# A change to a kernel

A Trainium2 kernel in raw Bass. Each change is traced through the code before it is run; then its result is given, and at the end why.

## The inputs

From the reference program:

~~~python
D_MODEL = 1024
BATCH = 1
SEQ = 512
DEPTH = 1
DEC_BATCH = 8
DEC_SEQ = 16
PAST_LEN = 256
CHUNK = 64
N_MEM = 256
H_A = 8
HD_A = 128
H_KV = 2
H_IDX = 16
D_IDX = 64
TOPK_MAX = 256
Q_BLOCK = 128
H_G = 4
DK_G = 128
DV_G = 256
GATE_RANK = 16
GATE_TEMP = 16.0
H_M = 4
HD_M = 256
N_GROUPS = 4
E_PER_GROUP = 8
N_EXPERTS = N_GROUPS * E_PER_GROUP
D_EXPERT = 256
TOP_E = 2
MOE_BLOCK = 128
N_BRANCH = 3
EPS = 1e-6
NEG_INF = -1e30
SPLITS = (H_A * HD_A, H_KV * HD_A, H_KV * HD_A,
          H_IDX * D_IDX, D_IDX, H_IDX,
          H_G * DK_G, H_G * DK_G, H_G * DV_G,
          GATE_RANK, H_G * DV_G,
          H_M * HD_M,
          N_BRANCH * D_MODEL)
D_IN = sum(SPLITS)
kernel_name = 'hybrid_stream_dsa_gla_hmoe'
_drawn_inputs = setup_inputs
def setup_inputs(seed: int = 0) -> dict:
    key = jax.random.key(seed)
    ks = iter(jax.random.split(key, 48))
    nrm = lambda shape, scale=1.0: jax.random.normal(next(ks), shape, jnp.float32) * scale
    gain = lambda shape: 1.0 + 0.1 * nrm(shape)
    D = D_MODEL
    return {
        'x_prompt': nrm((BATCH, SEQ, D)),
        'x_sample': nrm((DEC_BATCH, DEC_SEQ, D)),
        'mem_prompt': nrm((BATCH, N_MEM, D)),
        'cache_k': nrm((DEPTH, DEC_BATCH, PAST_LEN, H_KV, HD_A)),
        'cache_v': nrm((DEPTH, DEC_BATCH, PAST_LEN, H_KV, HD_A)),
        'cache_idx_k': nrm((DEPTH, DEC_BATCH, PAST_LEN, D_IDX)),
        'state_gla': nrm((DEPTH, DEC_BATCH, H_G, DK_G, DV_G)),
        'cache_mem_k': nrm((DEPTH, DEC_BATCH, N_MEM, H_M, HD_M)),
        'cache_mem_v': nrm((DEPTH, DEC_BATCH, N_MEM, H_M, HD_M)),
        'attn_norm_g': gain((DEPTH, D)),
        'w_in': nrm((DEPTH, D, D_IN), D ** -0.5),
        'q_norm_g': gain((DEPTH, HD_A)),
        'k_norm_g': gain((DEPTH, HD_A)),
        'idx_k_norm_g': gain((DEPTH, D_IDX)),
        'w_gla_gate_up': nrm((DEPTH, GATE_RANK, H_G * DK_G), GATE_RANK ** -0.5),
        'b_gla_gate_up': nrm((DEPTH, H_G * DK_G), 0.1),
        'gla_out_norm_g': gain((DEPTH, DV_G)),
        'mem_norm_g': gain((DEPTH, D)),
        'w_mem_kv': nrm((DEPTH, D, 2 * H_M * HD_M), D ** -0.5),
        'mem_q_norm_g': gain((DEPTH, HD_M)),
        'mem_k_norm_g': gain((DEPTH, HD_M)),
        'w_branch_a': nrm((DEPTH, H_A * HD_A, D), (H_A * HD_A) ** -0.5),
        'w_branch_g': nrm((DEPTH, H_G * DV_G, D), (H_G * DV_G) ** -0.5),
        'w_branch_m': nrm((DEPTH, H_M * HD_M, D), (H_M * HD_M) ** -0.5),
        'w_out': nrm((DEPTH, D, D), D ** -0.5),
        'ffn_norm_g': gain((DEPTH, D)),
        'w_group_router': nrm((DEPTH, D, N_GROUPS), D ** -0.5),
        'b_group_router': nrm((DEPTH, N_GROUPS), 0.01),
        'w_expert_router': nrm((DEPTH, D, N_EXPERTS), D ** -0.5),
        'b_expert_router': nrm((DEPTH, N_EXPERTS), 0.01),
        'w_exp_gate': nrm((DEPTH, N_EXPERTS, D, D_EXPERT), D ** -0.5),
        'w_exp_up': nrm((DEPTH, N_EXPERTS, D, D_EXPERT), D ** -0.5),
        'w_exp_down': nrm((DEPTH, N_EXPERTS, D_EXPERT, D), D_EXPERT ** -0.5),
    }
def setup_inputs(seed=0):
    import zlib
    import numpy as np
    out = dict(_drawn_inputs(seed))
    spreads = {}
    factors = {}
    for name, (base, spread) in spreads.items():
        noise = np.random.default_rng([zlib.crc32(name.encode()), seed]).standard_normal(out[name].shape)
        drawn = base * np.exp(spread * noise) if base else spread * noise
        out[name] = __import__('jax').numpy.asarray(drawn.astype(out[name].dtype))
    for name, factor in factors.items():
        out[name] = (out[name] * factor).astype(out[name].dtype)
    return out
~~~

## The kernel

This version passes the check below. Parts that the changes do not touch are left out, as marked.

~~~python
from contextlib import ExitStack
import concourse.bass as bass
from concourse import mybir
F32 = mybir.dt.float32
I32 = mybir.dt.int32
U32 = mybir.dt.uint32
ALU = mybir.AluOpType
ACT = mybir.ActivationFunctionType
AX_X = mybir.AxisListType.X
P = 128
BANK = 512
CHUNK = 64
EPS = 1e-6
NEG = -1e30
TAKEN = -3e38
GATE_TEMP = 16.0
TOPK_MAX = 256
def build(nc, a, o):
    _, TP, D = a["x_prompt"].shape
    B, TB, _ = a["x_sample"].shape
    TS = B * TB
    PAST = a["cache_k"].shape[2]
    KV, HD = a["cache_k"].shape[3:]
    DI = a["cache_idx_k"].shape[3]
    M, HM, HDM = a["cache_mem_k"].shape[2:]
    HG, DK, DV = a["state_gla"].shape[2:]
    RANK = a["w_gla_gate_up"].shape[1]
    HA = a["w_branch_a"].shape[1] // HD
    NG = a["w_group_router"].shape[2]
    NE, _, DF = a["w_exp_gate"].shape[1:]
    EPG = NE // NG
    D_IN = a["w_in"].shape[2]
    HI = (D_IN - (HA + 2 * KV) * HD - DI - 2 * HG * DK - 2 * HG * DV - RANK - HM * HDM - 3 * D) // (DI + 1)
    KD = D // P
    T = TP + TS
    NTP = TP // P
    NT = T // P
    NM = M // P
    TOPK_P = min(TOPK_MAX, TP // 4)
    TOPK_S = min(TOPK_MAX, (PAST + TB) // 4)
    GQ = HA // KV
    PB = PAST // P
    KS = PAST + TS
# ... lines 44 to 47 left out
    (C_QA, C_KA, C_VA, C_QI, C_KI, C_WI, C_QG, C_KG, C_VG, C_LR, C_GO, C_QM, C_GB) = offs
# ... lines 49 to 55 left out
    w_in = a["w_in"][0].rearrange("(k p) c -> p k c", p=P)
    w_mem = a["w_mem_kv"][0].rearrange("(k p) c -> p k c", p=P)
    w_out = a["w_out"][0].rearrange("(k p) c -> p k c", p=P)
    w_br = [a["w_branch_" + n][0].rearrange("(k p) c -> p k c", p=P) for n in "gma"]
# ... lines 60 to 65 left out
    with ExitStack() as ctx:
# ... lines 67 to 70 left out
        HTW, MGW, RGW, TWW = KD * (T + M), KD * T, 2 * KD * BANK, 4 * KD * P
# ... lines 72 to 75 left out
        hT = bulk[:, 0:HTW].rearrange("p (k t) -> p k t", k=KD)
        region_m = bulk[:, HTW:HTW + MGW]
        merged = region_m.rearrange("p (k t) -> p k t", k=KD)
        region_r = bulk[:, HTW + MGW:HTW + MGW + RGW]
        ring = [region_r[:, s * KD * BANK:(s + 1) * KD * BANK].rearrange("p (k c) -> p k c", k=KD) for s in range(2)]
        region_t = bulk[:, HTW + MGW + RGW:]
        tw = [region_t[:, s * KD * P:(s + 1) * KD * P].rearrange("p (k c) -> p k c", k=KD) for s in range(4)]
# ... lines 83 to 86 left out
        arena = sb("arena", 80 * 256)
        def cut(region, kib, words):
            w0 = int(kib * 256)
            return region[:, w0:w0 + words]
        work_w = [(t + 1) * P for t in range(NTP)] + [KS]
        work_all = sb("work_all", sum(work_w))
        work = [work_all[:, sum(work_w[:t]):sum(work_w[:t + 1])] for t in range(NT)]
        mix = sb("mix", 4 * T)
        sg = [mix[:, q * T:(q + 1) * T] for q in range(2)]
        prod = [mix[:, (2 + q) * T:(3 + q) * T] for q in range(2)]
# ... lines 97 to 99 left out
        ident, cum_p, suf_p, cum_s, suf_s, before, ones, other, tri = (cst[:, n * P:(n + 1) * P] for n in range(9))
# ... lines 101 to 124 left out
        ps = [ctx.enter_context(nc.psum_tensor(f"ps{n}", [P, BANK], F32)) for n in range(8)]
# ... lines 126 to 139 left out
        goT = cut(arena, 20, KD * T).rearrange("p (k t) -> p k t", k=KD)
# ... lines 141 to 152 left out
        state_s = [cut((region_r, region_t)[b % 2], 4 * (b // 2), HG * DV).rearrange("p (h v) -> p h v", h=HG) for b in range(B)]
        kdm = [la[:, NTP, :], mix[:, 2 * HG * DV:2 * HG * DV + BANK]]
        on = mix[:, HG * DV:2 * HG * DV]
        mv = cut(arena, 0, NM * D).rearrange("p (m c) -> p m c", m=NM)
        mkT = cut(arena, 8, KD * M).rearrange("p (k m) -> p k m", k=KD)
        qmT = cut(arena, 16, KD * T).rearrange("p (k t) -> p k t", k=KD)
        pmT = cut(arena, 36, NM * HM * TP).rearrange("p (m h t) -> p m h t", m=NM, h=HM)
        mkn = cut(arena, 56, NM * D).rearrange("p (m c) -> p m c", m=NM)
        zq = cut(arena, 52, 2 * KD * TS).rearrange("p (e x y t) -> p e x y t", e=2, x=KD, y=B // 2)
        pm = [cut(arena, 60, HM * M), mix[:, 0:HM * M]]
        om_s = mix[:, HM * M:2 * HM * M]
        kmT = [cut(region_r, 16 + 8 * n, KD * M).rearrange("p (k m) -> p k m", k=KD) for n in range(2)]
        kvb = [x.rearrange("p (m c) -> p m c", m=NM) for x in (cut(arena, 64, NM * D), cut(arena, 72, NM * D),
                                                               cut(region_r, 0, NM * D), cut(region_r, 8, NM * D))]
        vlate = [x.rearrange("p (m c) -> p m c", m=NM) for x in (cut(arena, 8, NM * D), cut(region_r, 16, NM * D),
                                                                 cut(region_r, 24, NM * D))]
        qaT = cut(arena, 0, KD * T).rearrange("p (k t) -> p k t", k=KD)
        kT = cut(arena, 20, KV * T).rearrange("p (k t) -> p k t", k=KV)
        va = cut(arena, 25, NT * KV * HD).rearrange("p (t c) -> p t c", t=NT)
        kn = cut(arena, 30, NT * KV * HD).rearrange("p (t c) -> p t c", t=NT)
        kc = cut(arena, 35, B * PB * KV * HD).rearrange("p (b s c) -> p b s c", b=B, s=PB)
        kcT = cut(arena, 51, B * KV * PAST).rearrange("p (b k s) -> p b k s", b=B, k=KV)
        paT = [cut(arena, 51 + 8 * n, 4 * BANK).rearrange("p (s h t) -> p s h t", s=4, h=GQ) for n in range(2)]
# ... lines 176 to 182 stand in the diff
        h2T = cut(arena, 60, KD * T).rearrange("p (k t) -> p k t", k=KD)
        g_ffn = tw[0].rearrange("p k c -> p (k c)")
        NR = NG + NE
        w_rt = tw[1].rearrange("p k c -> p (k c)")[:, 0:KD * NR].rearrange("p (k c) -> p k c", k=KD)
        b_rt = tw[2].rearrange("p k c -> p (k c)")[:, 0:NR]
        rti = sb("rti", 64, I32)
# ... lines 189 to 216 left out
        tw_in = [sem(f"tw_in{s}") for s in range(4)]
# ... lines 218 to 225 left out
        t_full = [sem(f"t_full{s}") for s in range(4)]
# ... lines 227 to 232 left out
        n_full, n_free_act = sem("n_full"), sem("n_free_act")
        sq_ok, qn_ok, qT_full, qT_ok, kv_ok = (sem(n) for n in ("sq_ok", "qn_ok", "qT_full", "qT_ok", "kv_ok"))
# ... lines 235 to 246 left out
        sg_ok = [sem(f"sg_ok{q}") for q in range(2)]
        m_prod = [sem(f"m_prod{q}") for q in range(2)]
        merged_ok = sem("merged_ok")
# ... lines 250 to 262 left out
        lg_full, lg_ok, pr_ok, prn_ok, prT_full, prT_ok, oa_full, oa_ok = (
            sem(n) for n in ("lg_full", "lg_ok", "pr_ok", "prn_ok", "prT_full", "prT_ok", "oa_full", "oa_ok"))
# ... lines 265 to 290 left out
        index = {kind: [n for n, it in enumerate(items) if it[0] == kind] for kind in ("vg", "mk", "mv", "qm", "kv", "qa", "out")}
        normed = [n for n, it in enumerate(items) if it[0] in NORMED]
        by_act = [n for n, it in enumerate(items) if it[0] in ("vg", "mv")]
# ... lines 294 to 297 left out
        def item_out(n):
            if n in normed:
                return qn_ok, normed.index(n) + 1
            if n in by_act:
                return n_free_act, by_act.index(n) + 1
            return x1_ok, index["out"].index(n) + 1
        def normed_before(kind):
            return normed.index(index[kind][-1]) + 1
        U_QI, U_QK, U_GO, U_MERGE = 1, 3, 5, [7, 11, 15]
        rows_in, ROWS_IN = tw_in[0:3], 16 * (U_MERGE[2] + 3)
# ... lines 308 to 310 left out
            if 4 <= b < 7:
                return vlate[b - 4], vlate_in[b - 4], 16
            return (kvb[0], kvb_in[0], 16 * 4) if b == 7 else (kvb[b], kvb_in[b], 16 * 3)
        def k_group(n):
            return (kmA_ok, n // 2 + 1) if n % 2 == 0 else (kmD_ok, KMD + n // 2 + 1)
# ... lines 316 to 321 stand in the diff
            return [(e, 2 * pp + q, 2 * hp + j) for j in range(2) for q in range(2)]
        def oT_bank(n):
            return {NT - 2: (6, 7), NT - 1: (0, 2)}.get(n, (0, 1))
        def o_part(n, h):
            return ps[3 + (2 * n + h // 2 + 2) % 3][:, (h % 2) * DV:(h % 2 + 1) * DV]
        block = ctx.enter_context(nc.Block())
        @block.sync
        def _(sp):
# ... lines 330 to 333 left out
            sp.dma_start(wsm[:, :, 0:DI + HI], w_in[:, :, C_KI:C_KI + DI + HI]).then_inc(wsm_in, 16)
            sp.dma_start(wsm[:, :, DI + HI:], w_in[:, :, C_LR:C_LR + RANK]).then_inc(wsm_in, 16)
            def narrow_job(col, u):
                with sp.Fori(0, 2) as i:
                    for s in range(4):
                        at = sp.snap(i * (4 * P) + (col + s * P))
                        sp.wait_ge(t_full[s], i + u)
                        sp.dma_start(tw[s], w_in[:, :, bass.ds(at, P)]).then_inc(tw_in[s], 16)
            def merge_job(br, u):
                with sp.Fori(0, 4) as i:
                    for q in range(2):
                        sp.wait_ge(t_full[2 * q + 1], i + u)
                        sp.dma_start(tw[2 * q + 1], w_br[br][:, :, bass.ds(i * (2 * P) + q * P, P)]).then_inc(tw_in[2 * q + 1], 16)
                        sp.wait_ge(t_full[2 * q], i + u)
                        sp.dma_start(tw[2 * q], w_in[:, :, bass.ds(i * (2 * P) + (C_GB + BR_GATE[br] * D + q * P), P)])\
                          .then_inc(tw_in[2 * q], 16)
            def wide_fill(f):
                if f >= 2:
                    sp.wait_ge(n_full, last_item[f - 2] + 1)
                src, col = fills[f]
                sp.dma_start(ring[f % 2], src[:, :, col:col + BANK]).then_inc(ring_in[f % 2], 16)
            narrow_job(C_QI, U_QI)
            wide_fill(0)
            wide_fill(1)
# ... lines 358 to 364 left out
            sp.wait_ge(st_out[1], 16 * B // 2)
            merge_job(0, U_MERGE[0])
            sp.wait_ge(st_out[0], 16 * B // 2)
            for f in range(2, 8):
                wide_fill(f)
# ... lines 370 to 378 stand in the diff
            sp.dma_start(w_rt[:, :, 0:NG], a["w_group_router"][0].rearrange("(p k) g -> p k g", p=P)).then_inc(rtw_in, 16)
            sp.dma_start(w_rt[:, :, NG:NR], a["w_expert_router"][0].rearrange("(p k) g -> p k g", p=P)).then_inc(rtw_in, 16)
            sp.dma_start(b_rt[:, 0:NG], a["b_group_router"].partition_broadcast(P)).then_inc(rtw_in, 16)
            sp.dma_start(b_rt[:, NG:NR], a["b_expert_router"].partition_broadcast(P)).then_inc(rtw_in, 16)
            def load_gate_up(e):
# ... lines 384 to 424 left out
        def _(pe):
            mm, tr = nc.tensor.matmul, nc.tensor.transpose
            for s in range(4):
                pe.sem_inc(t_full[s], 1)
# ... lines 429 to 441 left out
            for t in range(NT):
                if t >= 2:
                    pe.wait_ge(kid_ok, t - 1)
                for k in range(KD):
                    last = mm(ps[2 + t % 2][:, 0:DI + HI], hT[:, k, t * P:(t + 1) * P], wsm[:, k, 0:DI + HI],
                              start=k == 0, stop=k == KD - 1)
                last.then_inc(kiw_full, 1)
            for k in range(KD):
                mm(ps[4][0:RANK, 0:TP], wsm[:, k, DI + HI:], hT[:, k, 0:TP], start=k == 0, stop=k == KD - 1)
            for k in range(KD):
                last = mm(ps[5][0:RANK, 0:TS], wsm[:, k, DI + HI:], hT[:, k, TP:T], start=k == 0, stop=k == KD - 1)
            last.then_inc(glr_full, 1)
            pe.wait_ge(kid_ok, NT)
            for t in range(NT):
                last = tr(ps[6 + t // 4][:, (t % 4) * P:(t % 4 + 1) * P], kid[:, t, :], ident)
            last.then_inc(kidT_full, 1)
            def narrow_job(u):
                with pe.Fori(0, 2) as i:
                    for s in range(4):
                        b = 2 * (s % 2)
                        pe.wait_ge(tw_in[s], i * 16 + u * 16)
                        if s >= 2:
                            pe.wait_ge(t_free[s - 2], i + (u + 1))
                        else:
                            pe.wait_ge(t_free[s + 2], i + u)
                        for k in range(KD):
                            mm(ps[b][:, 0:TP], tw[s][:, k, :], hT[:, k, 0:TP], start=k == 0, stop=k == KD - 1)
# ... lines 469 to 475 stand in the diff
                    for k in range(KD):
                        mm(ps[4 * q + 1][:, 0:TP], tw[2 * q][:, k, :], hT[:, k, 0:TP], start=k == 0, stop=k == KD - 1)
                        last = mm(ps[4 * q + 3][:, 0:TS], tw[2 * q][:, k, :], hT[:, k, TP:T],
                                  start=k == 0, stop=k == KD - 1)
                    last.then_inc(t_full[2 * q], 1)
                    if type(i) is int and q == 0:
                        if before_branch is not None:
                            before_branch()
                        pe.wait_ge(*ready)
                    pe.wait_ge(tw_in[2 * q + 1], i * 16 + u * 16)
                    for k in range(KD):
                        mm(ps[4 * q][:, 0:TP], tw[2 * q + 1][:, k, :], src[:, k, 0:TP], start=k == 0, stop=k == KD - 1)
                        last = mm(ps[4 * q + 2][:, 0:TS], tw[2 * q + 1][:, k, :], src[:, k, TP:T],
                                  start=k == 0, stop=k == KD - 1)
                    last.then_inc(t_full[2 * q + 1], 1)
                for q in range(2):
                    block_step(0, q)
# ... lines 493 to 498 stand in the diff
                src = {"mk": mkn[:, t % NM, c * BANK:(c + 1) * BANK], "kv": kn[:, t, :]}.get(kind, qn[j % 2])
                pe.wait_ge(qn_ok, j + 1)
                if j >= 2:
                    pe.wait_ge(qT_ok, j - 1)
                for k in range(KV if kind == "kv" else 4):
                    last = tr(ps[6 + j % 2][:, k * P:(k + 1) * P], src[:, k * P:(k + 1) * P], ident)
                last.then_inc(qT_full, 1)
            def project(kinds, hooks={}, before_last=None):
                lag = None
                for n, (kind, f, t, c) in enumerate(items):
                    if kind not in kinds:
                        continue
                    if n in hooks:
                        hooks[n]()
                    lhs, tok = (merged, t * P) if kind == "out" else (hT, t * P + T * (kind in ("mk", "mv")))
                    if f != items[n - 1][1] or n == 0:
                        pe.wait_ge(ring_in[f % 2], 16 * (f // 2 + 1))
                    if n >= 2:
                        pe.wait_ge(*item_out(n - 2))
                    for k in range(KD):
                        last = mm(ps[4 + n % 2][:, :], lhs[:, k, tok:tok + P], ring[f % 2][:, k, :],
                                  start=k == 0, stop=k == KD - 1)
                    last.then_inc(n_full, 1)
                    if lag is not None:
                        item_transposes(lag)
                    lag = n if n in normed else None
                if lag is not None and before_last is not None:
                    before_last()
                if lag is not None:
                    item_transposes(lag)
# ... lines 529 to 673 left out
            pe.wait_ge(n_free_act, len(index["vg"]))
# ... lines 675 to 692 left out
            for q in range(2):
                pe.wait_ge(m_prod[q], 4 + 1)
# ... lines 695 to 720 left out
            def cache_logits(b):
# ... lines 722 to 724 left out
                if b == 0:
                    pe.wait_ge(qT_ok, normed_before("qm"))
# ... lines 727 to 747 left out
            pe.wait_ge(qT_ok, normed_before("qm") - 4)
            pe.wait_ge(qn_ok, normed_before("qm"))
            pe.wait_ge(n_free_act, len(by_act))
# ... lines 751 to 764 left out
            for x in range(KD):
                last = tr(ps[6 + x // 4][:, (x % 4) * P:(x % 4 + 1) * P], pm[0][:, x * P:(x + 1) * P], ident)
# ... lines 767 to 773 left out
                mem_values(n)
            pe.wait_ge(os_ok, OS + 2)
            for x in range(KD):
                last = tr(ps[6 + x // 4][:, (x % 4) * P:(x % 4 + 1) * P], om_s[:, x * P:(x + 1) * P], ident)
            last.then_inc(osT_full, 1)
            pe.wait_ge(om_ok, KD)
# ... lines 780 to 789 stand in the diff
                    for s in range(PB):
                        last = tr(ps[b % 2][:, (k * PB + s) * P:(k * PB + s + 1) * P], kc[:, b, s, k * P:(k + 1) * P], ident)
                last.then_inc(kcT_full, 1)
            pe.wait_ge(kcT_ok, B)
# ... lines 794 to 800 stand in the diff
                    last.then_inc(lsT_full, 1)
            pe.wait_ge(lsT_ok, KV * PB)
            pe.wait_ge(vc_in, 16 * B)
            def attend_transposes(n):
                j, h = n // HA, n % HA
# ... lines 806 to 815 stand in the diff
                    return
# ... lines 817 to 825 stand in the diff
                        last = mm(dst[:, :], va[:, s, k * P:(k + 1) * P], pT[:, s, :, :], start=s == 0, stop=s == nb - 1)
                else:
                    mm(dst[:, :], va[:, NTP, k * P:(k + 1) * P], pT[:, PB, :, :], start=True, stop=False)
                    out = dst[:, :].rearrange("p (h t) -> p h t", h=GQ)
                    for b in range(B):
                        for s in range(PB):
                            last = mm(out[:, :, b * TB:(b + 1) * TB], kc[:, b, s, k * P:(k + 1) * P],
                                      pT[:, s, :, b * TB:(b + 1) * TB], start=False, stop=(b, s) == (B - 1, PB - 1))
                last.then_inc(oa_full, 1)
            n = 0
# ... lines 836 to 844 stand in the diff
                        for s in range(PB):
# ... lines 846 to 861 stand in the diff
            project(("out",))
            n = 0
            for t in range(NT):
                pe.wait_ge(h2_ok, t + 1)
                for h in range(2):
                    if n >= 2:
                        pe.wait_ge(h2T_ok, n - 1)
                    for k in range(4):
                        last = tr(ps[n % 2][:, k * P:(k + 1) * P], h2[:, t, (4 * h + k) * P:(4 * h + k + 1) * P], ident)
# ... lines 871 to 965 left out
        def _(act):
# ... lines 967 to 975 left out
            for n in range(2 * (NT + NM)):
                act.wait_ge(xT_full, n + 1)
                t, h = n // 2, n % 2
                go(hT[:, 4 * h:4 * h + 4, t * P:(t + 1) * P], ps[n % 2][:, :].rearrange("p (k t) -> p k t", k=4),
                   ACT.Copy).then_inc(hT_ok, 1)
# ... lines 981 to 987 left out
            go(glrT[0:RANK, 0:TP], ps[4][0:RANK, 0:TP], ACT.Copy)
            go(glrT[0:RANK, TP:T], ps[5][0:RANK, 0:TS], ACT.Copy).then_inc(glr_ok, 1)
            act.wait_ge(kidT_full, 1)
            go(kiT[:, 0:TP], ps[6][:, :], ACT.Copy)
            go(kiT[:, TP:T], ps[7][:, 0:TS], ACT.Copy).then_inc(kiT_ok, 1)
            def narrow_out(dst, func, u):
                with act.Fori(0, 2) as i:
                    for s in range(4):
                        b = 2 * (s % 2)
                        act.wait_ge(t_full[s], i + (u + 1))
                        go(dst[:, bass.ds(i * 4 + s, 1), 0:TP], ps[b][:, 0:TP].unsqueeze(1), func)
                        go(dst[:, bass.ds(i * 4 + s, 1), TP:T], ps[b + 1][:, 0:TS].unsqueeze(1), func).then_inc(t_free[s], 1)
            def gates(u, m):
                with act.Fori(0, 4) as i:
                    for q in range(2):
                        act.wait_ge(m_prod[q], i + (4 * m + 1))
# ... lines 1004 to 1009 stand in the diff
                act.wait_ge(qT_full, j + 1)
                src = ps[6 + j % 2][:, :].rearrange("p (k t) -> p k t", t=P)
                tok = slice(t * P, (t + 1) * P)
                if kind == "mk":
                    last = go(mkT[:, 4 * c:4 * c + 4, tok], src, ACT.Copy)
                elif kind == "kv":
                    last = go(kT[:, :, tok], src[:, 0:KV, :], ACT.Copy)
                elif kind == "qa":
                    last = go(qaT[:, 4 * c:4 * c + 4, tok], src, ACT.Copy, scale=gcol_q)
                elif t < NTP:
                    for d in range(2):
                        last = go(qmT[:, 4 * c + d:4 * c + 4:2, tok], src[:, d::2, :], ACT.Copy, scale=gcol_qm[:, d:d + 1])
                else:
                    act.wait_ge(zq_ok, ZQ + 1)
                    for d in range(2):
                        for e in range(2):
                            half = slice(e * TB, (e + 1) * TB)
                            last = go(zq[:, e, 4 * c + d:4 * c + 4:2, :, half],
                                      src[:, d::2, :].rearrange("p k (y t) -> p k y t", t=2 * TB)[:, :, :, half],
                                      ACT.Copy, scale=gcol_qm[:, d:d + 1])
                last.then_inc(qT_ok, 1)
            def project_out(kinds, hooks={}, before_last=None):
                lag = None
                for n, (kind, f, t, c) in enumerate(items):
# ... lines 1034 to 1038 left out
                    src = ps[4 + n % 2]
                    if n in by_act:
                        dst = (vg if kind == "vg" else mv)[:, t, c * BANK:(c + 1) * BANK]
                        go(dst, src[:, :], ACT.Copy).then_inc(n_free_act, 1)
                    else:
                        j = normed.index(n)
                        if j >= 2:
                            act.wait_ge(qn_ok, j - 1)
# ... lines 1047 to 1049 left out
                        go(sq[j % 2][:, 0:w], src[:, 0:w], ACT.Square).then_inc(sq_ok, 1)
# ... lines 1051 to 1067 left out
            for g in range(4):
                act.wait_ge(ciT_full, g + 1)
                go(ciT[:, 2 * g:2 * g + 2, :], ps[g % 2][:, :].rearrange("p (b s) -> p b s", b=2), ACT.Copy).then_inc(ciT_ok, 1)
            for g in range(4):
                act.wait_ge(ciT_full, 4 + g + 1)
                go(wB[:, 4 * g:4 * g + 4, :], ps[2 + g % 2][:, :].rearrange("p (h t) -> p h t", h=4), ACT.Copy).then_inc(ciT_ok, 1)
# ... lines 1074 to 1076 left out
            go(zabs, zabs, ACT.Exp, scale=-1.0).then_inc(act_step, 1)
            act.wait_ge(act_step, 1)
            go(zabs, zabs, ACT.Ln, bias=1.0).then_inc(act_step, 1)
            def decayed(n):
# ... lines 1081 to 1088 left out
                go(enb, ps[0][:, :].rearrange("p (h t) -> p h t", h=HG), ACT.Exp, scale=-1.0).then_inc(eb_ok, 1)
                act.wait_ge(suf_full, n + 1)
                go(kdf, ps[1][:, :].rearrange("p (h t) -> p h t", h=HG), ACT.Exp).then_inc(kdf_ok, 1)
# ... lines 1092 to 1120 left out
            for q in range(2):
                act.wait_ge(m_prod[q], 4 + 1)
            def cache_transposed(b):
                if b >= 2:
                    act.wait_ge(lms_full, LMS + b - 1)
                for g in (0, 2):
                    n = 4 * b + g
                    act.wait_ge(kmT_full, n + 1)
                    go(kmT[b % 2][:, 2 * g:2 * g + 2, :], ps[n % 2][:, :].rearrange("p (k m) -> p k m", k=2), ACT.Copy)                        .then_inc(kmA_ok, 1)
# ... lines 1130 to 1144 left out
            def mem_valued(n):
                act.wait_ge(om_full, n + 1)
                go(qmT[:, n, 0:TP], ps[om_bank[n % 4]][:, :], ACT.Copy).then_inc(om_ok, 1)
# ... lines 1148 to 1158 left out
            for e in range(2):
                half = slice(e * TB, (e + 1) * TB)
                last = go(zq[:, e, 0:4, :, half], ps[6][:, :].rearrange("p (x y t) -> p x y t", x=4, t=2 * TB)[:, :, :, half], ACT.Copy)
# ... lines 1162 to 1165 left out
            go(om_s[:, 0:BANK], ps[2][:, :], ACT.Copy).then_inc(os_ok, 1)
# ... lines 1167 to 1169 left out
            for d in range(2):
                last = go(qmT[:, d::2, TP:TP + 2 * 32].rearrange("p h (y t) -> p h y t", t=32),
                          ps[6][:, :].rearrange("p (y d h t) -> p d h y t", y=2, d=2, h=HM)[:, d], ACT.Copy)
            last.then_inc(osT_ok, 1)
            gates(U_MERGE[1], 1)
            for q in range(2):
                act.wait_ge(m_prod[q], 8 + 1)
            project_out(("kv", "qa"))
            for b in range(B):
                act.wait_ge(kcT_full, b + 1)
# ... lines 1180 to 1193 stand in the diff
                act.wait_ge(lg_ok, n + 1)
                if n >= 3:
                    act.wait_ge(prT_full, n - 2)
                go(pr[n % 3][:, 0:w], lg[n % 3][:, 0:w], ACT.Exp, bias=nmx[:, n % 4:n % 4 + 1], scale=HD ** -0.5,
# ... lines 1198 to 1206 stand in the diff
            n = 0
            for t in range(NT):
                for h in range(2):
                    act.wait_ge(h2T_full, n + 1)
                    go(h2T[:, 4 * h:4 * h + 4, t * P:(t + 1) * P], ps[n % 2][:, :].rearrange("p (k t) -> p k t", k=4),
                       ACT.Copy).then_inc(h2T_ok, 1)
                    n += 1
            act.wait_ge(rt_step, 1)
            go(ge5, gs5, ACT.Exp).then_inc(act_step, 1)
            act.wait_ge(rt_step, 3)
            go(rs5[7], rs5[6], ACT.Exp).then_inc(act_step, 1)
            def rows_out(s, at, w):
                for g in range(2):
                    act.wait_ge(hsT_full, at + g)
                    go(hsT[s][:, 4 * g:4 * g + 4, 0:w], ps[g][:, :].rearrange("p (k t) -> p k t", k=4)[:, :, 0:w], ACT.Copy)\
# ... lines 1222 to 1225 left out
            def hid_out(s, at, w):
                act.wait_ge(hidT_full, at)
                go(hidT[s][:, :, 0:w], ps[4 + s][:, 0:DF].rearrange("p (f t) -> p f t", f=NF)[:, :, 0:w], ACT.Copy).then_inc(hidT_ok, 1)
# ... lines 1229 to 1243 left out
        def _(dve):
            v = nc.vector
            steps = [0]
            def link(ins):
                steps[0] += 1
                ins.then_inc(dve_step, 1)
                dve.wait_ge(dve_step, steps[0])
# ... lines 1251 to 1259 left out
            for q in range(2):
                dve.sem_inc(m_prod[q], 1)
# ... lines 1262 to 1272 left out
            for t in range(NT):
                dve.wait_ge(kiss_ok, t + 1)
                rstd(rsk[:, t:t + 1], ssk[:, t:t + 1], DI)
                src = ps[2 + t % 2]
# ... lines 1277 to 1279 left out
                v.tensor_scalar(wi[:, t, :], src[:, DI:DI + HI], HI ** -0.5 * DI ** -0.5, None, ALU.mult).then_inc(kid_ok, 1)
# ... lines 1281 to 1304 left out
            for b in range(B):
# ... lines 1306 to 1308 left out
                for s in range(PB):
                    for par in range(2):
                        h8 = slice(par * HI // 2, (par + 1) * HI // 2)
                        src = ps[2 * (b % 2) + par][:, s * HI * TB // 2:(s + 1) * HI * TB // 2]
# ... lines 1313 to 1320 left out
            v.tensor_copy(work[NTP][:, 0:PAST], ps[2][:, 0:PAST]).then_inc(scs_ok, 1)
# ... lines 1322 to 1373 left out
            def updated(n):
# ... lines 1375 to 1378 left out
                for h in range(HG):
                    src = ps[6 + h // 2][:, (h % 2) * DV:(h % 2 + 1) * DV]
# ... lines 1381 to 1412 left out
            def merge(u, m):
                with dve.Fori(0, 4) as i:
                    for q in range(2):
                        dve.wait_ge(sg_ok[q], i + (4 * m + 1))
                        dve.wait_ge(t_full[2 * q + 1], i + (u + 1))
                        sum_ = merged[:, bass.ds(i * 2 + q, 1), :]
                        dst = prod[q].unsqueeze(1) if m else sum_
                        v.tensor_tensor(dst[:, :, 0:TP], sg[q][:, 0:TP].unsqueeze(1), ps[4 * q][:, 0:TP].unsqueeze(1), ALU.mult)
                        v.tensor_tensor(dst[:, :, TP:T], sg[q][:, TP:T].unsqueeze(1), ps[4 * q + 2][:, 0:TS].unsqueeze(1), ALU.mult)\
                            .then_inc(m_prod[q], 1)
                        if m:
                            dve.wait_ge(m_prod[q], i + (4 * m + 2))
                            v.tensor_tensor(sum_, sum_, prod[q].unsqueeze(1), ALU.add).then_inc(merged_ok, 1)
            merge(U_MERGE[0], 0)
            def project_norm(kinds):
                for n in normed:
# ... lines 1429 to 1443 left out
                    if kind in ("qm", "qa"):
                        x.then_inc(qn_ok, 1)
# ... lines 1446 to 1448 left out
                    v.tensor_tensor(dst.rearrange("p (h d) -> p h d", d=hd), q3, g[:, 0:hd].unsqueeze(1).to_broadcast([P, nh, hd]),
                                    ALU.mult).then_inc(qn_ok, 1)
# ... lines 1451 to 1493 left out
            for d in range(2):
                last = v.tensor_copy(qmT[:, d::2, TP + 2 * 32:T].rearrange("p h (y t) -> p h y t", t=32),
                                     ps[7][:, :].rearrange("p (y d h t) -> p d h y t", y=2, d=2, h=HM)[:, d])
            last.then_inc(osT_ok, 1)
            merge(U_MERGE[1], 1)
            project_norm(("kv", "qa"))
            def attend_max(n):
                t = s_tiles[n // HA]
# ... lines 1502 to 1514 stand in the diff
                w = work_w[s_tiles[n // HA]]
                if n + 1 < NT * HA:
                    attend_max(n + 1)
                dve.wait_ge(pr_ok, n + 1)
                link(v.reciprocal(rsm[:, n % 4:n % 4 + 1], sm[:, n % 4:n % 4 + 1]))
                v.tensor_scalar(pr[n % 3][:, 0:w], pr[n % 3][:, 0:w], rsm[:, n % 4:n % 4 + 1], None, ALU.mult).then_inc(prn_ok, 1)
# ... lines 1521 to 1527 stand in the diff
                _, f, t, c = items[n]
                dve.wait_ge(n_full, n + 1)
                v.tensor_tensor(x1[:, t, c * BANK:(c + 1) * BANK], ps[4 + n % 2][:, :], xr[:, t, c * BANK:(c + 1) * BANK], ALU.add)\
                    .then_inc(x1_ok, 1)
            dve.wait_ge(rtw_in, 80)
            dve.wait_ge(ssf_ok, NT)
            rstd(rsf[:, 0:NT], ssf[:, 0:NT], D)
# ... lines 1535 to 1539 left out
            def first_index(out, x, top, w):
                c = r_tmp[:, :, 0:w]
                link(v.tensor_tensor(c, x, per(top, w), ALU.not_equal))
                link(v.scalar_tensor_tensor(c, c, 1000.0, iota_e[:, :, 0:w], ALU.mult, ALU.add))
                link(v.tensor_reduce(out, c, AX_X, ALU.min))
            dve.wait_ge(rt_full, 1)
            link(v.tensor_tensor(lt, ps[2][:, 0:NT * NR].rearrange("p (t c) -> p t c", t=NT),
                                 b_rt.unsqueeze(1).to_broadcast([P, NT, NR]), ALU.add))
# ... lines 1548 to 1561 left out
            v.tensor_tensor(hot_both, hot0, hot1, ALU.add).then_inc(rt_step, 1)
# ... lines 1563 to 1627 left out
        def _(pool):
# ... lines 1629 to 1681 left out
            def states_in(e):
                if e:
                    for s in range(4):
                        pool.wait_ge(t_full[s], U_MERGE[0])
# ... lines 1686 to 1689 left out
            def decayed_k(n):
# ... lines 1691 to 1693 left out
                if t == NTP:
                    pool.wait_ge(qem_ok, 1)
                    pool.wait_ge(qe_ok, 1)
                    src = qe[0].rearrange("p h (y e t) -> p h y e t", y=B // 2, e=2)
# ... lines 1698 to 1720 left out
            pool.wait_ge(n_free_act, len(by_act))
            g.dma_start(o["mv_p"][0, 0].rearrange("(m p) h d -> p m (h d)", p=P), mv).then_inc(mem_out, 16)
            pool.wait_ge(qn_ok, normed_before("mk"))
            for m in range(NM):
                g.dma_start(o["mk_p"][0, 0].rearrange("(m p) h d -> m p (h d)", p=P)[m], mkn[:, m, :]).then_inc(mem_out, 16)
            pool.wait_ge(qT_full, normed_before("mk"))
# ... lines 1727 to 1731 left out
            for b in range(4, 2 * B):
# ... lines 1733 to 1742 left out
                else:
                    dst, landed, _ = v_tile(b - B)
                    cached("cache_mem_v", b - B, dst, landed)
            for s in range(4):
                pool.wait_ge(t_full[s], U_MERGE[1] + 4)
            for b in range(B):
                g.dma_start(kc[:, b, :, :], a["cache_k"][0, b].rearrange("(s p) k d -> p s (k d)", p=P)).then_inc(kc_in, 16)
            pool.wait_ge(qn_ok, normed_before("kv"))
            for src, dp, ds in ((kn, "k_p", "k_s"), (va, "v_p", "v_s")):
                g.dma_start(o[dp][0, 0].rearrange("(t p) k d -> p t (k d)", p=P), src[:, 0:NTP, :]).then_inc(kv_out, 16)
                g.dma_start(o[ds][0].rearrange("b t k d -> (b t) (k d)"), src[:, NTP, :]).then_inc(kv_out, 16)
# ... lines 1754 to 1756 left out
            for s in range(4):
                pool.wait_ge(t_full[s], U_MERGE[2] + 4)
# ... lines 1759 to 1799 left out
def kernel(**inputs):
# ... lines 1801 to 1804 left out
    depth, db, past, kv, hd = arrays["cache_k"].shape
    _, tp, _ = arrays["x_prompt"].shape
    _, tb, _ = arrays["x_sample"].shape
# ... lines 1808 to 1822 left out
~~~

## The check

Each version is built for the chip and then run in the instruction-level simulator with its race detector on. The run must end, and the outputs must be finite and agree with the reference within bounds. A version can fail by a data race, a semaphore race, a deadlock, NaN or inf, wrong values, a read of memory that it has not written, or a refusal by the build. The simulator fills memory that was never written with NaN and refuses most reads of bytes that still belong to an earlier tile.

## Change 1, to the kernel above

~~~diff
--- before.py
+++ after.py
@@ -176,7 +176,7 @@
         lsT = cut(arena, 67, KV * PB * BANK).rearrange("p (k s h t) -> p k s h t", k=KV, s=PB, h=GQ)
         lg = [mix[:, q * BANK:(q + 1) * BANK] for q in range(3)]
         pr = [mix[:, (3 + q) * BANK:(4 + q) * BANK] for q in range(2)] + [cut(arena, 75, BANK)]
-        lg_bank, prT_bank = (0, 1, 6), (2, 3, 7)
+        gexp = [cut(region_r, 2.5 * n, T) if n < 6 else cut(arena, 67 + 2.5 * (n - 6), T) for n in range(KD)]
         xr = cut(arena, 0, NT * D).rearrange("p (t d) -> p t d", t=NT)
         x1 = cut(arena, 20, NT * D).rearrange("p (t d) -> p t d", t=NT)
         h2 = cut(arena, 40, NT * D).rearrange("p (t d) -> p t d", t=NT)
@@ -316,6 +316,8 @@
         BR_GATE = [1, 2, 0]
         s_tiles = [NT - 1] + list(range(NTP))
         om_bank = (0, 1, 4, 5)
+        steps_by = [12 + sum(1 + (i % 3 > 0) for i in range(n + 1)) for n in range(NT * HA)]
+        gated_after = [min(n for n in range(NT * HA) if steps_by[n] >= (KD + 2) * (g + 1)) for g in range(KD - 1)]
         gla_tiles = [NTP] + list(range(NTP))
         def round_of(r):
             e, hp, pp = 1 - r // 4, r // 2 % 2, r % 2
@@ -370,9 +372,19 @@
             merge_job(1, U_MERGE[1])
             for f in range(8, 11):
                 wide_fill(f)
-            merge_job(2, U_MERGE[2])
-            for f in range(11, 13):
-                wide_fill(f)
+            for n in range(KD):
+                s = n % 4
+                sp.wait_ge(t_full[s], U_MERGE[2] + n // 4)
+                c = C_GB + BR_GATE[2] * D + n * P
+                sp.dma_start(tw[s], w_in[:, :, c:c + P]).then_inc(tw_in[s], 16)
+            wide_fill(11)
+            for n in range(KD):
+                s = n % 4
+                sp.wait_ge(t_full[s], U_MERGE[2] + 2 + n // 4)
+                sp.dma_start(tw[s], w_br[2][:, :, n * P:(n + 1) * P]).then_inc(tw_in[s], 16)
+            for q in range(2):
+                sp.wait_ge(m_prod[q], 4 * 2 + 1 + 3)
+            wide_fill(12)
             for s in range(4):
                 sp.wait_ge(t_full[s], U_MERGE[2] + 4)
             sp.dma_start(g_ffn, a["ffn_norm_g"].partition_broadcast(P)).then_inc(rtw_in, 16)
@@ -469,7 +481,7 @@
                             last = mm(ps[b + 1][:, 0:TS], tw[s][:, k, :], hT[:, k, TP:T], start=k == 0, stop=k == KD - 1)
                         last.then_inc(t_full[s], 1)
             def merge_job(u, m, ready, before_branch=None):
-                src = (goT, qmT, qaT)[m]
+                src = (goT, qmT)[m]
                 def block_step(i, q):
                     pe.wait_ge(m_prod[q], i + (4 * m + 1))
                     pe.wait_ge(tw_in[2 * q], i * 16 + u * 16)
@@ -493,6 +505,34 @@
                 with pe.Fori(0, 3) as i:
                     for q in range(2):
                         block_step(pe.snap(i + 1), q)
+            def gate_steps():
+                for n in range(KD):
+                    s, bank, small = n % 4, ps[7 - n % 2], ps[5][:, (n % 2) * TS:(n % 2 + 1) * TS]
+                    pe.wait_ge(tw_in[s], 16 * (U_MERGE[2] + n // 4))
+                    if n >= 2:
+                        pe.wait_ge(sg_ok[n % 2], 8 + n // 2)
+                    for k in range(KD):
+                        mm(bank[:, 0:TP], tw[s][:, k, :], hT[:, k, 0:TP], start=k == 0, stop=k == KD - 1)
+                        yield
+                    if n:
+                        pe.wait_ge(sg_ok[(n - 1) % 2], 8 + (n - 1) // 2 + 1)
+                    for k in range(KD):
+                        last = mm(small, tw[s][:, k, :], hT[:, k, TP:T], start=k == 0, stop=k == KD - 1)
+                        if k == KD - 1:
+                            last.then_inc(t_full[s], 1)
+                        if k % 4 == 3:
+                            yield
+            def branch_a():
+                for n in range(KD):
+                    s, q = n % 4, n % 2
+                    pe.wait_ge(m_prod[q], 4 * 2 + 1 + n // 2)
+                    if n == 1:
+                        pe.wait_ge(sg_ok[1], 12)
+                    pe.wait_ge(tw_in[s], 16 * (U_MERGE[2] + 2 + n // 4))
+                    for k in range(KD):
+                        mm(ps[4 * q][:, 0:TP], tw[s][:, k, :], qaT[:, k, 0:TP], start=k == 0, stop=k == KD - 1)
+                        last = mm(ps[4 * q + 2][:, 0:TS], tw[s][:, k, :], qaT[:, k, TP:T], start=k == 0, stop=k == KD - 1)
+                    last.then_inc(t_full[s], 1)
             def item_transposes(n):
                 kind, _, t, c = items[n]
                 j = normed.index(n)
@@ -780,10 +820,16 @@
             merge_job(U_MERGE[1], 1, (osT_ok, OSTK + 2))
             for q in range(2):
                 pe.wait_ge(m_prod[q], 8 + 1)
-            project(("kv", "qa"))
+            gates = gate_steps()
+            def first_gates():
+                pe.wait_ge(qT_ok, normed_before("qa") - 1)
+                for n in range(4):
+                    next(gates)
+            project(("kv", "qa"), before_last=first_gates)
             pe.wait_ge(qT_ok, normed_before("qa"))
             pe.wait_ge(kc_in, 16 * B)
             for b in range(B):
+                next(gates)
                 if b >= 2:
                     pe.wait_ge(kcT_ok, b - 1)
                 for k in range(KV):
@@ -794,7 +840,7 @@
             for k in range(KV):
                 for s in range(PB):
                     n = k * PB + s
-                    dst = ps[2 + n][:, :].rearrange("p (h t) -> p h t", h=GQ)
+                    dst = ps[(2, 3, 4, 0)[n]][:, :].rearrange("p (h t) -> p h t", h=GQ)
                     for b in range(B):
                         last = mm(dst[:, :, b * TB:(b + 1) * TB], kcT[:, b, k, s * P:(s + 1) * P],
                                   qaT[:, k * GQ:(k + 1) * GQ, TP + b * TB:TP + (b + 1) * TB], start=True, stop=True)
@@ -806,10 +852,10 @@
                 t = s_tiles[j]
                 nb = work_w[t] // P
                 pe.wait_ge(prn_ok, n + 1)
-                if n >= 3:
-                    pe.wait_ge(prT_ok, n - 2)
+                if n >= 2:
+                    pe.wait_ge(prT_ok, n - 1)
                 for s in range(nb):
-                    last = tr(ps[prT_bank[n % 3]][:, s * P:(s + 1) * P], pr[n % 3][:, s * P:(s + 1) * P], ident)
+                    last = tr(ps[2 + n % 2][:, s * P:(s + 1) * P], pr[n % 3][:, s * P:(s + 1) * P], ident)
                 last.then_inc(prT_full, 1)
             def attend_values(n):
                 if n % GQ < GQ - 1:
@@ -817,9 +863,9 @@
                 t, k, w = s_tiles[n // HA], n % HA // GQ, n // GQ
                 nb = work_w[t] // P
                 pe.wait_ge(prT_ok, n + 1)
-                if w >= 2:
-                    pe.wait_ge(oa_ok, w - 1)
-                dst = ps[4 + w % 2]
+                if w:
+                    pe.wait_ge(oa_ok, w)
+                dst = ps[4]
                 pT = paT[w % 2]
                 if t < NTP:
                     for s in range(nb):
@@ -836,9 +882,9 @@
             for j, t in enumerate(s_tiles):
                 for h in range(HA):
                     k = h // GQ
-                    dst = ps[lg_bank[n % 3]]
-                    if n >= 3:
-                        pe.wait_ge(lg_ok, n - 2)
+                    dst = ps[n % 2]
+                    if n >= 2:
+                        pe.wait_ge(lg_ok, n - 1)
                     if t < NTP:
                         last = mm(dst[:, 0:work_w[t]], qaT[:, h, t * P:(t + 1) * P], kT[:, k, 0:work_w[t]], start=True, stop=True)
                     else:
@@ -846,16 +892,22 @@
                             tr(dst[:, s * P:(s + 1) * P], lsT[:, k, s, h % GQ, :], ident)
                         last = mm(dst[:, PAST:KS], qaT[:, h, TP:T], kT[:, k, TP:T], start=True, stop=True)
                     last.then_inc(lg_full, 1)
+                    for _ in range(1 + (n % 3 > 0)):
+                        next(gates)
                     if n >= 3:
                         attend_values(n - 3)
                     if n >= 2:
                         attend_transposes(n - 2)
                     n += 1
             attend_transposes(n - 2)
+            next(gates)
             attend_transposes(n - 1)
+            next(gates)
             attend_values(n - 1)
-            pe.wait_ge(oa_ok, NT * KV - 1)
-            merge_job(U_MERGE[2], 2, (oa_ok, NT * KV))
+            for _ in gates:
+                pass
+            pe.wait_ge(oa_ok, NT * KV)
+            branch_a()
             for q in range(2):
                 pe.wait_ge(m_prod[q], 12 + 1)
             pe.wait_ge(merged_ok, 16)
@@ -1004,6 +1056,10 @@
                         act.wait_ge(t_full[2 * q], i + (u + 1))
                         go(sg[q][:, 0:TP], ps[4 * q + 1][:, 0:TP], ACT.Sigmoid)
                         go(sg[q][:, TP:T], ps[4 * q + 3][:, 0:TS], ACT.Sigmoid).then_inc(sg_ok[q], 1)
+            def gate_exp(n):
+                act.wait_ge(t_full[n % 4], U_MERGE[2] + 1 + n // 4)
+                go(gexp[n][:, 0:TP], ps[7 - n % 2][:, 0:TP], ACT.Exp, scale=-1.0)
+                go(gexp[n][:, TP:T], ps[5][:, (n % 2) * TS:(n % 2 + 1) * TS], ACT.Exp, scale=-1.0).then_inc(sg_ok[n % 2], 1)
             def item_transposed(n):
                 kind, _, t, c = items[n]
                 j = normed.index(n)
@@ -1180,14 +1236,14 @@
                 go(kcT[:, b, :, :], ps[b % 2][:, :].rearrange("p (k s) -> p k s", k=KV), ACT.Copy).then_inc(kcT_ok, 1)
             for n in range(KV * PB):
                 act.wait_ge(lsT_full, n + 1)
-                go(lsT[:, n // PB, n % PB, :, :], ps[2 + n][:, :].rearrange("p (h t) -> p h t", h=GQ), ACT.Copy)\
+                go(lsT[:, n // PB, n % PB, :, :], ps[(2, 3, 4, 0)[n]][:, :].rearrange("p (h t) -> p h t", h=GQ), ACT.Copy)\
                     .then_inc(lsT_ok, 1)
             def attend_transposed(n):
                 nb, w = work_w[s_tiles[n // HA]] // P, n // GQ
                 act.wait_ge(prT_full, n + 1)
                 if w >= 2:
                     act.wait_ge(oa_full, w - 1)
-                go(paT[w % 2][:, 0:nb, n % GQ, :], ps[prT_bank[n % 3]][:, 0:nb * P].rearrange("p (s t) -> p s t", t=P), ACT.Copy)\
+                go(paT[w % 2][:, 0:nb, n % GQ, :], ps[2 + n % 2][:, 0:nb * P].rearrange("p (s t) -> p s t", t=P), ACT.Copy)\
                     .then_inc(prT_ok, 1)
             for n in range(NT * HA):
                 w = work_w[s_tiles[n // HA]]
@@ -1198,9 +1254,11 @@
                    accum_out=sm[:, n % 4:n % 4 + 1]).then_inc(pr_ok, 1)
                 if n >= 2:
                     attend_transposed(n - 2)
+                if n in gated_after:
+                    gate_exp(gated_after.index(n))
             for n in (NT * HA - 2, NT * HA - 1):
                 attend_transposed(n)
-            gates(U_MERGE[2], 2)
+            gate_exp(KD - 1)
             act.wait_ge(x1_ok, 2 * NT)
             for t in range(NT):
                 go(h2[:, t, :], x1[:, t, :], ACT.Square, accum_out=ssf[:, t:t + 1]).then_inc(ssf_ok, 1)
@@ -1502,13 +1560,13 @@
                 dve.wait_ge(lg_full, n + 1)
                 if n >= 3:
                     dve.wait_ge(pr_ok, n - 2)
-                link(v.tensor_tensor_reduce(lg[n % 3][:, 0:work_w[t]], ps[lg_bank[n % 3]][:, 0:work_w[t]], work[t], 1.0, TAKEN,
+                link(v.tensor_tensor_reduce(lg[n % 3][:, 0:work_w[t]], ps[n % 2][:, 0:work_w[t]], work[t], 1.0, TAKEN,
                                             ALU.add, ALU.max, mx[:, n % 4:n % 4 + 1]))
                 v.tensor_scalar(nmx[:, n % 4:n % 4 + 1], mx[:, n % 4:n % 4 + 1], -HD ** -0.5, None, ALU.mult).then_inc(lg_ok, 1)
             def attend_out(w):
                 t, k = s_tiles[w // KV], w % KV
                 dve.wait_ge(oa_full, w + 1)
-                v.tensor_copy(qaT[:, k * GQ:(k + 1) * GQ, t * P:(t + 1) * P], ps[4 + w % 2][:, :].rearrange("p (h t) -> p h t", h=GQ))\
+                v.tensor_copy(qaT[:, k * GQ:(k + 1) * GQ, t * P:(t + 1) * P], ps[4][:, :].rearrange("p (h t) -> p h t", h=GQ))\
                     .then_inc(oa_ok, 1)
             attend_max(0)
             for n in range(NT * HA):
@@ -1521,7 +1579,16 @@
                 if n >= GQ and n % GQ == 2:
                     attend_out(n // GQ - 1)
             attend_out(NT * KV - 1)
-            merge(U_MERGE[2], 2)
+            for n in range(KD):
+                s, q = n % 4, n % 2
+                dve.wait_ge(sg_ok[q], 8 + n // 2 + 1)
+                link(v.tensor_scalar(gexp[n], gexp[n], 1.0, None, ALU.add))
+                link(v.reciprocal(gexp[n], gexp[n]))
+                dve.wait_ge(t_full[s], U_MERGE[2] + 3 + n // 4)
+                v.tensor_tensor(prod[q][:, 0:TP], gexp[n][:, 0:TP], ps[4 * q][:, 0:TP], ALU.mult)
+                v.tensor_tensor(prod[q][:, TP:T], gexp[n][:, TP:T], ps[4 * q + 2][:, 0:TS], ALU.mult).then_inc(m_prod[q], 1)
+                dve.wait_ge(m_prod[q], 4 * 2 + 2 + n // 2)
+                v.tensor_tensor(merged[:, n, :], merged[:, n, :], prod[q], ALU.add).then_inc(merged_ok, 1)
             dve.wait_ge(kv_out, 64)
             dve.wait_ge(xr_in, 64)
             for n in index["out"]:
~~~

### Trace

1. The hunks in order:
- Buffers: `lg_bank`/`prT_bank` go. `gexp[0..5]` sit in region_r at 0 to 15 KiB, `gexp[6..7]` in arena at 67 to 72 KiB.
- Tables: `steps_by` and `gated_after`.
- SP: merge 2 is unrolled into 8 gate loads, fill 11, 8 branch loads, an `m_prod` wait and fill 12.
- PE: `merge_job` loses its third source. `gate_steps` uses banks 7, 6 and 5. `branch_a` uses 0, 2, 4 and 6.
- PE: `first_gates` enters the kv/qa projection, and one gate step enters each kcT iteration. The lsT banks become 2, 3, 4, 0.
- PE: prT goes to banks 2/3, values to bank 4, logits to 0/1, with tighter waits and gate steps between heads.
- ACT: `gate_exp` replaces the sigmoid gates. DVE: a direct loop replaces `merge`.

2. Step counts. A gate yields 8 times for the large product and twice for the small one, so 8 gates give 80 yields. Calls: 4 in `first_gates`, 8 in the kcT loop, then over 40 heads 14·1 + 26·2 = 66, then 2 in the tail, total 80. No `next` meets StopIteration, and the final `for _ in gates` drains the generator. `steps_by` runs 13, 15, 17, 18, 20, and so on, so `gated_after` = 0, 4, 10, 16, 22, 28, 34, all distinct.

3. Does ACT wait for a gate that PE issues only later? `gate_exp(1)` follows head 4 on ACT. PE issues steps 19 and 20 in its head 4, and their `t_full` increment comes no later. In the other direction, step 19 waits `sg_ok[0] >= 9`, which is `gate_exp(0)` after ACT head 0. Gate 2 starts at step 21 in head 5 and also needs 9. Gate 7 starts with `sg_ok[1] >= 11`, supplied by `gate_exp(5)` after head 28. Its small part in the tail needs `sg_ok[0] >= 12`, supplied after head 34. No cycle arises.

4. Semaphore totals. `t_full[s]` enters at 15, two gates bring it to 17 and two branches to 19, which matches `U_MERGE[2] + 4`. `tw_in[s]` reaches 240, 256, 272, 288. PE waits 16·15, 16·16, 16·17, 16·18 and `ROWS_IN` is 16·18. SP load of gate 4 waits `t_full[0] >= 16`, branch load 0 waits 17, branch load 4 waits 18: each overwrites a slot whose last reader has finished. `m_prod[q]` starts at 9, and branch n waits 9 + n//2. DVE raises it to 13, and the later wait is 13. `sg_ok` goes from 8 to 12. `merged_ok` goes from 8 to 16.

5. Does `first_gates` write bank 7 while a transposed item is in it? The normed items are mk 4, qm 10, kv 5, qa 10 = 29. The last has j = 28 and uses bank 6; j = 27 used bank 7. The hook waits `qT_ok >= 28`, so ACT has emptied bank 7. PE has already issued the transposes of j = 27 before the hook, so that wait can be met. The hook stays within the large part of gate 0. Bank 6 is first written at step 11, after `pe.wait_ge(qT_ok, normed_before("qa"))`. The group open in bank 7 is not disturbed: the Trainium skill states that a first matmul clears only its own bank in the quadrants it writes.

6. Bank 5. Step 9 writes it after the last items passed `qn_ok`, so the projection no longer needs it. Gate n ≥ 1 waits `sg_ok[(n - 1) % 2]` at 8 + (n-1)//2 + 1 before its small product, so ACT has finished the other half. That closes the bank conflict. The large bank is covered by the n-2 wait: gate 2 on bank 7 needs `sg_ok[0] >= 9`.

7. lsT in banks 2, 3, 4, 0. Bank 0 held kcT copies, and `kcT_ok >= B` precedes it. Bank 4 held the last projected item (index 42), finished under `qn_ok`. Attention starts after `lsT_ok >= 4`.

8. Attention reuse. Logits n on bank n%2 wait `lg_ok >= n - 1`, which is head n-2. Transposes n wait `prT_ok >= n - 1`, also head n-2. Values w wait `oa_ok >= w`, the previous copy out of bank 4. For a stall: PE head 14 calls `attend_values(11)`, w = 2, needing `attend_out(1)` at DVE head 10. That DVE head needs `lg_full` 12 from PE head 11 and `oa_full` 2 from PE head 10, both earlier. `attend_transposes(12)` needs `prn_ok` 13 from DVE head 12, which needs logits 13, and `prT_ok` 11 from ACT head 12. All are available. In the tail, w = 9 needs `attend_out(8)` at DVE head 38, whose `oa_full` 9 came in PE head 38.

9. `branch_a` banks. Bank 0 was last read for head 38, and `prn_ok >= 40` implies it. Bank 2 is covered by `prT_ok >= 40`, bank 4 by `oa_ok >= 10`. Bank 6 held gate 7, and `if n == 1: pe.wait_ge(sg_ok[1], 12)` covers it. The attention output in `qaT` is complete through `oa_ok >= 10`.

10. Memory under `gexp`. Ring 0 holds fill 10 for qa. `gate_exp(0)` waits `t_full[0] >= 16`, raised by a PE matmul behind every qa projection, and the Trainium skill says matmuls complete in program order. Fill 11 goes to ring 1 after the items of fill 9. Fill 12 overwrites ring 0 only after `m_prod[0]` and `m_prod[1]` reach 12, meaning branches 0 to 5 have read `gexp[0..5]`. `gexp[6..7]` overlie lsT (67 to 75), which is read only in heads 0 to 7; `gate_exp(6)` comes after head 34. paT ends at 67 and pr[2] starts at 75. The h2T write follows the output projection, after the merge.

11. Is `prod` written over live `pr`? prod[0] covers mix words 1280 to 1920, and head 39 uses pr[0] at 1536. DVE waits `t_full[0] >= 18`, a PE matmul behind those transposes. prod[1] lies behind the same engine order. xr overwrites qaT only after the pool waits 19 on all four `t_full`.

12. Arithmetic: exp(-x), plus 1, reciprocal is the sigmoid, finite for these gate logits. Both in-place DVE steps are linked before the next read, and `prod` is read after its `m_prod` wait (10 for n = 0). Each operation uses one PSUM input at most, with fp32 throughout. The column `C_GB + BR_GATE[2]*D + n*P` pairs with branch columns n, and merged block n matches the old 2i + q.

13. Unprinted pool loads around `vc_in` and the omitted projection lines cannot be examined; no changed line visibly depends on them. The riskiest access is the early gate write to bank 7 inside the projection, closed by `pe.wait_ge(qT_ok, normed_before("qa") - 1)` with j = 28 on bank 6. Next is ring 0 under `gexp`, closed by the `m_prod` wait before fill 12. No fault was found, so the forecast is a pass.

Verdict before the run: it passes the check (chance of passing: 87 in 100).

### Result

The version passed the check. It also gave the right result on a Trainium2 chip.

## Why change 1 passed

A near version failed with a data race:

~~~text
PsumBankConflict: PSUM bank conflict (core 0): Activation READ(ps6) and the earlier PE WRITE(ps6) both use PSUM bank 6, partitions 0-31, and nothing orders them: the earlier instruction is PE instruction #2206 and engine Activation is only synchronized with PE instructions through #2199.
Prior Instruction I-2803 :  PE Matmult out=[dt.float32@ps6_set:[[512, 128], [1, 512]]] in=[dt.float32@bulk_set+2688:[[24576, 128], [1, 512]], dt.float32@bulk_set+20864:[[24576, 128], [1, 128]]] start_tensor_calc=False stop_tensor_calc=False tile_size=(128, 128) tile_position=(0, 0) 
[cut]
~~~

From that version to this one (the hunks that bear on the fault; 5 others are left out):

~~~diff
--- before.py
+++ after.py
@@ -508,5 +508,5 @@
             def gate_steps():
                 for n in range(KD):
-                    s, bank, small = n % 4, ps[6 + n % 2], ps[5][:, (n % 2) * TS:(n % 2 + 1) * TS]
+                    s, bank, small = n % 4, ps[7 - n % 2], ps[5][:, (n % 2) * TS:(n % 2 + 1) * TS]
                     pe.wait_ge(tw_in[s], 16 * (U_MERGE[2] + n // 4))
                     if n >= 2:
@@ -815,9 +822,9 @@
                 pe.wait_ge(m_prod[q], 8 + 1)
             gates = gate_steps()
-            project(("kv", "qa"))
-            pe.wait_ge(qn_ok, normed_before("qa"))
-            pe.wait_ge(n_free_act, len(by_act))
-            for n in range(4):
-                next(gates)
+            def first_gates():
+                pe.wait_ge(qT_ok, normed_before("qa") - 1)
+                for n in range(4):
+                    next(gates)
+            project(("kv", "qa"), before_last=first_gates)
             pe.wait_ge(qT_ok, normed_before("qa"))
             pe.wait_ge(kc_in, 16 * B)
@@ -1052,5 +1059,5 @@
             def gate_exp(n):
                 act.wait_ge(t_full[n % 4], U_MERGE[2] + 1 + n // 4)
-                go(gexp[n][:, 0:TP], ps[6 + n % 2][:, 0:TP], ACT.Exp, scale=-1.0)
+                go(gexp[n][:, 0:TP], ps[7 - n % 2][:, 0:TP], ACT.Exp, scale=-1.0)
                 go(gexp[n][:, TP:T], ps[5][:, (n % 2) * TS:(n % 2 + 1) * TS], ACT.Exp, scale=-1.0).then_inc(sg_ok[n % 2], 1)
             def item_transposed(n):
~~~

The riskiest place is the first gate product, begun inside the qa projection while item transposes still pass through banks 6 and 7.

In the near version gate 0 used `ps[6 + n % 2]`, bank 6. Its four `next(gates)` came after `project(...)`, behind waits on `qn_ok`, `n_free_act` and the weight load `tw_in[0]` only. The 29 normed items make the last transposes j = 28, on `ps[6 + j % 2]`, also bank 6. ACT's copy out of it was ordered only by the later `pe.wait_ge(qT_ok, normed_before("qa"))`.

The message fits. The PE write's operands start at 2688 = 3·896 in `hT` and at 20864 = 20480 + 3·128 in `tw[0]`, so it is gate 0 at k = 3, the fourth early step. The ACT read is not printed as an instruction, but the code leaves the copy of item 28: item 26 had left bank 6 before the transposes of item 28 (`qT_ok` at `j - 1`), and `gate_exp(0)` waits for gate 0's own `t_full`.

Here gate 0 takes bank 7. `first_gates` first waits `qT_ok >= normed_before("qa") - 1`, 28, so ACT has emptied item 27 from bank 7. Item 28 goes to bank 6, and gate 1 reaches bank 6 only at step 11, behind the full wait of 29.

The deciding rule is in the message and the Trainium skill's page on PSUM: two engines may not use one bank and quadrant unordered, whatever the columns.

The trace in hindsight. The forecast was right. Step 5 decided it: "The hook waits `qT_ok >= 28`, so ACT has emptied bank 7", with j = 28 on bank 6. Recounts agree: 4 + 8 + 66 + 2 = 80 steps, `gated_after` at 0, 4, 10, 16, 22, 28, 34, `t_full` 15 to 19, and the `m_prod` wait of 12 before fill 12. Step 13 left `vc_in` and the omitted projection lines open; the pass settles them for the simulator, and the chip run gave the right result.

To carry over. When matmuls move earlier into a phase that still rotates PSUM banks, find which bank the last in-flight item uses and which wait shows its reader has finished. A wait that the transposes' input is ready (`qn_ok`) does not show that their output was copied out (`qT_ok`).
